# A change to a kernel

A Trainium2 kernel in Tile. Each change is traced through the code before it is run; then its result is given, and at the end why.

## The inputs

From the reference program:

~~~python
D_MODEL = 1024
BATCH = 1
SEQ = 1024
DEPTH = 1
GRID_W = 64
CTX_LEN = 256
D_MIX = D_MODEL
SSD_WIDTH = D_MIX // 2
SSD_HEADDIM = 64
SSD_HEADS = SSD_WIDTH // SSD_HEADDIM
SSD_GROUPS = 2
HEADS_PER_GROUP = SSD_HEADS // SSD_GROUPS
SSD_STATE = 128
SSD_CONV = 3
SSD_CHUNK = 128
XBC_WIDTH = SSD_WIDTH + 2 * SSD_GROUPS * SSD_STATE
FNET_WIDTH = D_MIX // 4
FNET_GROUPS = 4
FNET_GDIM = FNET_WIDTH // FNET_GROUPS
POOL_WINDOWS = (2, 4, 8, 16)
POOL_WIDTH = D_MIX // 4
POOL_GDIM = POOL_WIDTH // len(POOL_WINDOWS)
D_FF = 256 * ((8 * D_MODEL // 3 + 255) // 256)
FFN_CONV = 3
OFF_Z = 0
OFF_XBC = OFF_Z + SSD_WIDTH
OFF_DT = OFF_XBC + XBC_WIDTH
OFF_FNET = OFF_DT + 2 * SSD_HEADS
OFF_POOL = OFF_FNET + FNET_WIDTH
N_IN = OFF_POOL + POOL_WIDTH
ALPHA = (2.0 * DEPTH) ** 0.25
BETA = (8.0 * DEPTH) ** -0.25
EPS = 1e-6
kernel_name = "hybrid_ssd_fourier_pool_convffn_prefix"
~~~

The reference program's inputs, by name, type and shape:

~~~text
x: float32 [1, 1024, 1024]
c: float32 [1, 1024]
ctx: float32 [1, 256, 1024]
c_ctx: float32 [1024]
w_ada: float32 [1, 1024, 6144]
b_ada: float32 [1, 6144]
w_in: float32 [1, 1024, 2064]
ssd_conv_w: float32 [1, 3, 1024]
ssd_conv_b: float32 [1, 1024]
ssd_dt_bias: float32 [1, 2, 8]
ssd_a_log: float32 [1, 2, 8]
ssd_d: float32 [1, 8]
ssd_norm_w: float32 [1, 512]
fnet_w: float32 [1, 4, 64, 64]
pool_w: float32 [1, 4, 64, 64]
pool_scale: float32 [1, 256]
w_out: float32 [1, 1024, 1024]
ln1_g: float32 [1, 1024]
ln1_b: float32 [1, 1024]
ffn_w_up: float32 [1, 1024, 5632]
ffn_conv_w: float32 [1, 3, 3, 5632]
ffn_conv_b: float32 [1, 5632]
ffn_w_down: float32 [1, 2816, 1024]
ln2_g: float32 [1, 1024]
ln2_b: float32 [1, 1024]
~~~

## The kernel

This version passes the check below. Parts that the changes do not touch are left out, as marked.

~~~python
import math
from contextlib import ExitStack
import concourse.bass as bass
import concourse.tile as tile
from concourse import mybir
from concourse._compat import with_exitstack
F32 = mybir.dt.float32
F32R = mybir.dt.float32r
AF = mybir.ActivationFunctionType
ALU = mybir.AluOpType
PSUM = bass.MemoryType.PSUM
P = 128
D = 1024
T = 1024
NT = T // P
KD = D // P
NCTX = 256
DFF = 2816
NPAIR = DFF // P
ALPHA = 2.0 ** 0.25
EPS = 1e-6
def rev_ap(t, hi, n):
    a = t[:, hi : hi + 1]
    return bass.AP(a.tensor, a.offset, [list(a.ap[0]), [-1, n]])
@with_exitstack
# ... lines 26 to 30 left out
):
    nc = tc.nc
    V, S, G, TE = nc.vector, nc.scalar, nc.gpsimd, nc.tensor
    dbg = dbg or {}
    def dump(name, ap):
        if name in dbg:
            nc.sync.dma_start(dbg[name], ap)
    x, ctx_in = x[0], ctx_in[0]
    w_ada, b_ada, w_in, w_out = w_ada[0], b_ada, w_in[0], w_out[0]
    w_up, w_down = ffn_w_up[0], ffn_w_down[0]
    cp = ctx.enter_context(tc.tile_pool(name="cp", bufs=1))
    hp = ctx.enter_context(tc.tile_pool(name="hp", bufs=1))
    ps = ctx.enter_context(tc.tile_pool(name="ps", bufs=1, space=PSUM))
    sm = ctx.enter_context(tc.tile_pool(name="sm", bufs=2))
    qp = ctx.enter_context(tc.tile_pool(name="qp", bufs=1))
    slx = ExitStack()
    sl = slx.enter_context(tc.tile_pool(name="sl", bufs=1))
    def psa(name):
        return ps.tile([P, 1024], F32, tag="A", name=name, bufs=3)
    def psb(name):
        return ps.tile([P, 512], F32, tag="B", name=name, bufs=2)
    def qt(tag, name, shape=(P, 1024), dt=F32):
        return qp.tile(list(shape), dt, tag=tag, name=name)
    rings = {"raw": ("wr0", "wr1"), "W": ("W0", "W1"), "EM": ("EM0", "EM1"), "wp": ("w0", "w1")}
    turn = {}
    def ring(key, name, shape=(P, 1024), dt=F32):
        i = turn[key] = turn.get(key, -1) + 1
        return qt(rings[key][i % len(rings[key])], name, shape, dt)
    def half(tag, name, shape=(P, 512), dt=F32):
        return sl.tile(list(shape), dt, tag=tag, name=name, bufs=2)
    mat = cp.tile([P, 4, P], F32, name="mat")
    nc.sync.dma_start(mat, k_mat)
    ident, tri_f, tri_b, ones = mat[:, 0, :], mat[:, 1, :], mat[:, 2, :], mat[:, 3, :]
    prow = qt("q15", "prow", [P, P])
    V.memset(prow, 0.0)
    r0 = 0
    for src in (c, c_ctx, ssd_conv_w, ssd_conv_b, ssd_norm_w, pool_scale, b_ada[:, 0:2048]):
        v = src
        while len(v.shape) > 1 and v.shape[0] == 1:
            v = v[0]
        v = v.rearrange("t (r q) -> (t r) q", q=P) if len(v.shape) == 2 else v.rearrange("(r q) -> r q", q=P)
        n = v.shape[0]
        nc.sync.dma_start(prow[r0 : r0 + n, :], v)
        r0 += n
    tp = psb("prow_t")
    TE.transpose(tp[:, :P], prow, ident)
    col = cp.tile([P, 70], F32, name="col")
    V.tensor_copy(col, tp[:, :70])
    V.tensor_scalar(col[:, 62:70], col[:, 62:70], 1.0, None, op0=ALU.add)
    sil = cp.tile([P, KD, 32], F32, tag="sil", name="sil")
# ... lines 81 to 83 left out
    def cw(tap, tl):
        return col[:, 16 + tap * 8 + tl : 17 + tap * 8 + tl]
    def cb(tl):
        return col[:, 40 + tl : 41 + tl]
    def htile(tag, name):
        return hp.tile([P, KD, 512], F32R, tag=tag, name=name)
    def newton(r, v, n, name):
        t = sm.tile([P, n], F32, tag=f"rt{n}", name=f"{name}_t")
        V.tensor_tensor(t, r, r, op=ALU.mult)
        V.tensor_tensor(t, t, v, op=ALU.mult)
        V.tensor_scalar(t, t, -0.5, 1.5, op0=ALU.mult, op1=ALU.add)
        q = sm.tile([P, n], F32, tag=f"rq{n}", name=f"{name}_q")
        V.tensor_tensor(q, r, t, op=ALU.mult)
        return q
    def rstd(var, n, name, scale=1.0):
        v = sm.tile([P, n], F32, tag=f"rv{n}", name=f"{name}_v")
        V.tensor_scalar(v, var, scale, EPS, op0=ALU.mult, op1=ALU.add)
        s = sm.tile([P, n], F32, tag=f"rs{n}", name=f"{name}_s")
        S.activation(s, v, AF.Sqrt)
        r = sm.tile([P, n], F32, tag=f"rr{n}", name=f"{name}_r")
        V.reciprocal(r, s)
        return newton(r, v, n, name)
    def ln_stats(srcs, name):
        n = len(srcs)
        mv = sm.tile([P, n, 2], F32, tag=f"bmv{n}", name=f"{name}_mv")
        for i, src in enumerate(srcs):
            st = sm.tile([P, 2, 6], F32, tag="bst", name=f"{name}_st{i}")
            for j in range(2):
                V.bn_stats(st[:, j, :], src[:, j * 512 : (j + 1) * 512])
            V.bn_aggr(mv[:, i, :], st)
        r = rstd(mv[:, :, 1], n, name)
        nmr = sm.tile([P, n], F32, tag=f"nmr{n}", name=f"{name}_nmr")
        V.scalar_tensor_tensor(nmr, mv[:, :, 0], -1.0, r, op0=ALU.mult, op1=ALU.mult)
        return mv[:, :, 0], r, nmr
    def mod_transpose(xns, c0, name):
        n = len(xns)
        w, kk = n * P, 8 // n
        pt = psa(name)
        for k in range(kk):
            for i, xn in enumerate(xns):
                TE.transpose(pt[:, k * w + i * P : k * w + i * P + P], xn[:, (c0 + k) * P : (c0 + k + 1) * P], ident)
        return pt
    def mod_split(pt, n, c0, sc, sh, hi, lo, tmps, lo_eng):
        w, kk = n * P, 8 // n
        per = 512 // w
        for h in range(2):
            k0 = c0 + h * per
            tmp = tmps()
            a = hi(k0, k0 + per)
            for k in range(per):
                src = pt[:, (h * per + k) * w : (h * per + k + 1) * w]
                S.activation(a[:, k, :], src, AF.Identity, bias=sh(k0 + k), scale=sc(k0 + k))
                V.tensor_scalar(tmp[:, k * w : k * w + w], src, sc(k0 + k), sh(k0 + k), op0=ALU.mult, op1=ALU.add)
            lo_eng().tensor_tensor(lo(k0, k0 + per), tmp[:, 0:512].rearrange("p (k n) -> p k n", n=w), a.bitcast(F32),
                                   op=ALU.subtract)
    def cycle(*items):
        st = [-1]
        def nxt():
            st[0] += 1
            return items[st[0] % len(items)]
        return nxt
    def split(raw, hi, lo, eng=None):
        S.activation(hi, raw, AF.Identity)
        (eng or G).tensor_tensor(lo, raw, hi.bitcast(F32), op=ALU.subtract)
    ZW = 264
    def wraw(name):
        return ring("raw", name, [P, 4, ZW])
    wtags = cycle(("wh0", "wl0"), ("wh1", "wl1"))
    def wblock(c0, name, tags=None):
        raw = wraw(f"{name}_r")
        rv = raw[:].rearrange("p a b -> p (a b)")[:, 0:1024].rearrange("p (k n) -> p k n", n=P)
        nc.sync.dma_start(rv, w_in[:, c0 : c0 + P].rearrange("(k p) n -> p k n", p=P))
        th, tl = tags or wtags()
        wh, wl = qt(th, f"{name}_h", [P, KD, P], F32R), qt(tl, f"{name}_l", [P, KD, P], F32R)
        split(rv, wh[:], wl[:])
        return wh, wl
    def zload(j, q):
        raw = wraw(f"zb{j}{q}_r")
        rows = w_in[q * 512 : (q + 1) * 512, :].rearrange("(k p) n -> p k n", p=P)
        if j == 0:
            nc.sync.dma_start(raw[:, :, 0:16], rows[:, :, 1536:1552])
            nc.sync.dma_start(raw[:, :, 16:ZW], rows[:, :, 0:248])
        else:
            nc.sync.dma_start(raw, rows[:, :, 248:512])
        return raw
    def zsplit(j, q, raw, tags):
        wh, wl = qt(tags[0], f"zb{j}{q}_h", [P, 4, ZW], F32R), qt(tags[1], f"zb{j}{q}_l", [P, 4, ZW], F32R)
        split(raw[:], wh[:], wl[:])
        return wh, wl
    xr = {}
    def load_x(t):
        xr[t] = qt(f"q{t}", f"xr{t}")
        nc.sync.dma_start(xr[t], x[t * P : (t + 1) * P, :])
    wa = {}
    watag = cycle(*(f"q{i}" for i in range(8, 14)))
    def load_wa(hf, kk):
        wa[hf, kk] = qt(watag(), f"wa{hf}{kk}", [P, 2, 512])
        src = w_ada[kk * P : (kk + 1) * P, 0:2048].rearrange("p (s n) -> p s n", s=2)
        nc.sync.dma_start(wa[hf, kk], src[:, :, hf * 512 : hf * 512 + 512])
    zb = {}
    for t in range(4):
        load_x(t)
    zr = [zload(0, q) for q in range(2)]
    for kk in range(KD):
        load_wa(0, kk)
    for q in range(2):
        zb[0, q] = zsplit(0, q, zr[q], wtags())
    for kk in range(KD):
        load_wa(1, kk)
    for t in range(4, 8):
        load_x(t)
    zr = [zload(1, q) for q in range(2)]
    for q in range(2):
        zb[1, q] = zsplit(1, q, zr[q], (f"X{2 * q}", f"X{2 * q + 1}"))
    ctxr = [qt(f"q{14 + a}", f"ctxr{a}") for a in range(2)]
    for a in range(2):
        nc.sync.dma_start(ctxr[a], ctx_in[a * P : (a + 1) * P, :])
    hh = [htile("H0", "hh0"), htile("H1", "hh1")]
    hl = [htile("H2", "hl0"), htile("H3", "hl1")]
    ada1 = sl.tile([P, 2, 8, 2], F32, name="ada1")
    def ada_half(hf):
        pm = psb(f"pm{hf}")
        for kk in range(KD):
            for s in range(2):
                TE.matmul(pm[32 * s : 32 * s + 32, :], sil[:, kk, :], wa[hf, kk][:, s, :], start=kk == 0,
                          stop=kk == KD - 1)
        arow = half("xw", f"arow{hf}")
        V.tensor_copy(arow[0:64, :], pm[0:64, :])
        pcol = psb(f"pcol{hf}")
        for q in range(4):
            TE.transpose(pcol[:, q * 64 : q * 64 + 64], arow[0:64, q * P : q * P + P], ident[0:64, 0:64])
        f = slice(hf * 4, hf * 4 + 4)
        pcv = pcol[:, 0:256].rearrange("p (q s j) -> p s q j", s=2, j=32)
        bias = col[:, 54:70].rearrange("p (s f) -> p s f", s=2)[:, :, f]
        V.tensor_tensor(ada1[:, :, f, :], pcv[:, :, :, 0:2], bias.unsqueeze(3).broadcast_to([P, 2, 4, 2]), op=ALU.add)
    tmps = cycle(lambda: half("xw", "ht"), lambda: half("bc", "ht"))
    def latents(gi, c0s):
        for c0 in c0s:
            pt = mod_transpose([xr[4 * gi + i] for i in range(4)], c0, f"h{gi}_{c0}")
            mod_split(pt, 4, c0, lambda k: ada1[:, 1, k, 0:1], lambda k: ada1[:, 0, k, 0:1],
                      lambda a, b: hh[gi][:, a:b, :], lambda a, b: hl[gi][:, a:b, :], lambda: tmps()(),
                      cycle(G, V, G))
    def norm(dst, src, mu, r, nmr, i, eng):
        if eng is S:
            S.activation(dst, src, AF.Identity, bias=nmr[:, i : i + 1], scale=r[:, i : i + 1])
        else:
            eng.tensor_scalar(dst, src, mu[:, i : i + 1], r[:, i : i + 1], op0=ALU.subtract, op1=ALU.mult)
    st = ln_stats([xr[t] for t in range(4)], "ln1_0")
    for i in range(4):
        norm(xr[i], xr[i], *st, i, V)
    def d3(name):
        return sl.tile([P, 10, 16], F32, name=name)
    dtr = sl.tile([P, 10, 16], F32, tag="dtr", name="dtr")
    zs = nc.dram_tensor("z_scratch", [T, 512], F32, kind="Internal").ap()
    def dt_perm(ap):
        return ap.rearrange("p (d g h) -> p d g h", d=2, g=2)
    def dt_out(tl):
        return dtr[:, tl, :].rearrange("p (g d h) -> p d g h", d=2, g=2)
    def zmm(pt, j, t, k, first, last):
        wh, wl = zb[j, k // 4]
        ah = hh[t // 4][:, k, (t % 4) * P : (t % 4 + 1) * P]
        al = hl[t // 4][:, k, (t % 4) * P : (t % 4 + 1) * P]
        for i, (a, b) in enumerate(((ah, wh), (ah, wl), (al, wh))):
            TE.matmul(pt[:, j * 512 : j * 512 + ZW], a, b[:, k % 4, :], start=first and i == 0, stop=last and i == 2)
    def z_out(t, pt):
        V.tensor_copy(dt_out(t), dt_perm(pt[:, 0:16]))
        zst = ring("EM", f"zst{t}", [P, 512])
        S.activation(zst[:, 0:248], pt[:, 16:ZW], AF.Silu)
        S.activation(zst[:, 248:512], pt[:, 512 : 512 + ZW], AF.Silu)
        nc.sync.dma_start(zs[t * P : (t + 1) * P, :], zst)
    ada_half(0)
    latents(0, (0, 2))
    ada_half(1)
    latents(0, (4, 6))
    st = ln_stats([xr[t] for t in range(4, 8)], "ln1_1")
    for i in range(4):
        norm(xr[4 + i], xr[4 + i], *st, i, S if i % 2 else V)
    for t in range(4):
        pt = psa(f"pz{t}")
        for j in range(2):
            for k in range(KD):
                zmm(pt, j, t, k, k == 0, k == KD - 1)
        z_out(t, pt)
    latents(1, (0, 2, 4, 6))
    hch = [qt(f"q{8 + i}", f"hch{i}", [P, 4, NCTX], F32R) for i in range(2)]
    hcl = [qt(f"q{10 + i}", f"hcl{i}", [P, 4, NCTX], F32R) for i in range(2)]
    st = ln_stats([ctxr[0], ctxr[1]], "ln1_2")
    for i in range(2):
        norm(ctxr[i], ctxr[i], *st, i, S if i % 2 else V)
    adar = nc.dram_tensor("ada_scratch", [32, P], F32, kind="Internal").ap()
    aacc = {}
    ptags = [("W0", "W1", "q1", "q2", "q3")[i % 5] for i in range(10)]
    ptags += [("W0", "W1", "X0", "X1", "X2", "X3")[i % 6] for i in range(22)]
    def ada_piece(i):
        j, kk, q = i // 16, (i % 16) // 2, i % 2
        o = 2048 + j * 2048 + q * 1024
        if i % 16 < 2:
# ... lines 281 to 283 left out
        t = qt(ptags[i], f"wad{i}")
        nc.sync.dma_start(t, w_ada[kk * P : (kk + 1) * P, o : o + 1024])
        av = aacc[j, q][:]
        if i % 2:
            S.activation(t, t, AF.Identity, scale=sil[:, kk, 0:1])
            G.tensor_tensor(av, av, t, op=ALU.add)
        else:
            V.scalar_tensor_tensor(av, t, sil[:, kk, 0:1], av, op0=ALU.mult, op1=ALU.add)
    def ada_rows(j):
        pt = psb(f"pada{j}")
        arw = half("xw", f"arw{j}")
        for b in range(4):
            TE.matmul(pt[32 * b : 32 * b + 32, :], ones[:, 0:32], aacc[j, b // 2][:, (b % 2) * 512 : (b % 2) * 512 + 512],
                      start=True, stop=True)
        S.copy(arw, pt)
        for b in range(4):
            nc.sync.dma_start(adar[j * 16 + b * 4 : j * 16 + b * 4 + 4, :].rearrange("(o a) b -> o (a b)", o=1),
                              arw[32 * b : 32 * b + 1, :])
    npiece = [0]
    def pieces(n):
        for _ in range(n):
            if npiece[0] < 32:
                ada_piece(npiece[0])
                npiece[0] += 1
    for t in range(4, 8):
        pt = psa(f"pz{t}")
        for j in range(2):
            for k in range(KD):
                zmm(pt, j, t, k, k == 0, k == KD - 1)
        z_out(t, pt)
        pieces(2)
    wnext = wblock(512 + 4 * P, "wx4", ("q12", "q13"))
    for c0 in (0, 4):
        pt = mod_transpose(ctxr, c0, f"hc_{c0}")
        mod_split(pt, 2, c0, lambda k: ada1[:, 1, k, 1:2], lambda k: ada1[:, 0, k, 1:2],
                  lambda a, b: hch[a // 4][:, a % 4 : a % 4 + b - a, :], lambda a, b: hcl[a // 4][:, a % 4 : a % 4 + b - a, :],
                  lambda: tmps()(), cycle(G, V))
    def proj_feat(w, pt, mids=()):
        mids = list(mids)
        wh, wl = w
        for k in range(KD):
            for i, (a, b) in enumerate(((wh, hh), (wh, hl), (wl, hh))):
                for q in range(2):
                    TE.matmul(pt[:, q * 512 : q * 512 + 512], a[:, k, :], b[q][:, k, :],
                              start=k == 0 and i == 0, stop=k == KD - 1 and i == 2)
            if k % 2 == 1 and mids:
                for f in mids.pop(0):
                    f()
    def proj_ctx(whk, wlk, pt):
        i = 0
        for k in range(KD):
            ch_, cl_ = hch[k // 4][:, k % 4, :], hcl[k // 4][:, k % 4, :]
            for a, b in ((whk(k), ch_), (whk(k), cl_), (wlk(k), ch_)):
                TE.matmul(pt[:, 0:NCTX], a, b, start=i == 0, stop=i == 23)
                i += 1
    def dt_ctx():
        pt = psb("pdtc")
        proj_ctx(lambda k: zb[0, k // 4][0][:, k % 4, 0:P], lambda k: zb[0, k // 4][1][:, k % 4, 0:P], pt)
        dct = half("xw", "dct", [P, NCTX])
        V.tensor_copy(dct[0:16, :], pt[0:16, 0:NCTX])
        return dct
    par = sl.tile([P, 40], F32, name="par")
    nc.sync.dma_start(par[:, 0:16], ssd_dt_bias[0].rearrange("d h -> (d h)").partition_broadcast(P))
    nc.sync.dma_start(par[:, 16:32], ssd_a_log[0].rearrange("d h -> (d h)").partition_broadcast(P))
    nc.sync.dma_start(par[:, 32:40], ssd_d[0].partition_broadcast(P))
    dcol = par[:, 32:40]
    pe = sl.tile([P, 2, 17], F32, name="pe")
    nc.sync.dma_start(pe, k_pool)
    parp = sl.tile([P, 32], F32, name="parp")
# ... lines 353 to 355 left out
    def b10(ap):
        return ap.unsqueeze(1).broadcast_to([P, 10, 16])
    dtv, etot, ecs, ncs = (d3(n) for n in ("dtv", "etot", "ecs", "ncs"))
    nea = sl.tile([P, 16], F32, name="nea")
    wdec = sl.tile([P, 10, 16], F32, name="wdec")
    scr = nc.dram_tensor("cs_scratch", [P, P], F32, kind="Internal").ap()
    dts = {}
    def dsel(ap, d):
        return ap.rearrange("p (t d h) -> p t d h", d=2, h=4)[:, :, d, :]
    def dv(t, tl, d):
        return t[:, tl, :].rearrange("p (g d h) -> p g d h", g=2, d=2)[:, :, d, :]
    def decay_a(dct):
        for j in range(2):
            pt = psb(f"pdct{j}")
            TE.transpose(pt[:, 0:16], dct[0:16, j * P : (j + 1) * P], ident[0:16, 0:16])
            V.tensor_copy(dt_out(8 + j), dt_perm(pt[:, 0:16]))
        dtmp = qt("q15", "dtmp", [P, 6, 10, 16])
        dt1, dt2, dt3, dA, cs, tot = (dtmp[:, i] for i in range(6))
        V.tensor_tensor(dtr, dtr, b10(parp[:, 0:16]), op=ALU.add)
        V.tensor_scalar(dt1, dtr, -1.0, None, op0=ALU.mult)
        V.tensor_tensor(dt1, dt1, dtr, op=ALU.min)
        S.activation(dt1, dt1, AF.Exp)
        S.activation(nea, parp[:, 16:32], AF.Exp)
        V.tensor_scalar(dt2, dt1, 2.0, None, op0=ALU.add)
        V.reciprocal(dt3, dt2)
        V.tensor_tensor(dt1, dt1, dt3, op=ALU.mult)
        V.tensor_tensor(dt2, dt1, dt1, op=ALU.mult)
# ... lines 383 to 385 left out
        V.scalar_tensor_tensor(dt3, dt3, 1.0, dt1, op0=ALU.add, op1=ALU.mult)
        V.tensor_scalar(dtr, dtr, 0.0, None, op0=ALU.max)
        V.scalar_tensor_tensor(dtv, dt3, 2.0, dtr, op0=ALU.mult, op1=ALU.add)
# ... lines 389 to 391 left out
    def decay_b():
        dAf = dts["dA"].rearrange("p t n -> p (t n)")
        cs, tot = dts["cs"], dts["tot"]
        pt = psb("pcs")
        TE.matmul(pt[:, 0:160], tri_f, dAf, start=True, stop=True)
        TE.matmul(pt[:, 160:320], tri_b, dAf, start=True, stop=True)
# ... lines 398 to 405 left out
        V.tensor_tensor(wdec, tot, cs, op=ALU.subtract)
        S.activation(wdec, wdec, AF.Exp)
        V.tensor_tensor(wdec, wdec, dtv, op=ALU.mult)
        V.tensor_tensor(dv(wdec, 8, 0), dv(wdec, 8, 0), dv(etot, 9, 0), op=ALU.mult)
        V.tensor_tensor(dv(wdec, 9, 1), dv(wdec, 9, 1), dv(etot, 8, 1), op=ALU.mult)
    def decay_c():
        csf = dts["cs"].rearrange("p t n -> p (t n)")
        pt = psb("pcsT")
        TE.transpose(pt[:, 0:P], csf[:, 0:128], ident)
        csT = half("xw", "csT", [P, P])
        V.tensor_copy(csT, pt[:, 0:P])
        nc.sync.dma_start(scr, csT)
    blocks = [("B", 4), ("C", 6), ("B", 5), ("C", 7), ("x", 0), ("x", 1), ("x", 2), ("x", 3)]
    bT, cT, btok, xtok = [None] * 2, [None] * 2, [None] * 2, [None] * 4
    btc = sl.tile([P, 2, 256], F32, name="btc")
    xtc = [None]
    def xch(ch):
        return xtok[ch // 2][:, ch % 2, :]
    def conv1d(pt, n, tl, acc):
        S.activation(acc[:, 0:n], pt[:, 0:n], AF.Identity, bias=cb(tl), scale=cw(1, tl))
        V.scalar_tensor_tensor(acc[:, 1:n], pt[:, 0 : n - 1], cw(0, tl), acc[:, 1:n], op0=ALU.mult, op1=ALU.add)
        V.scalar_tensor_tensor(acc[:, 0 : n - 1], pt[:, 1:n], cw(2, tl), acc[:, 0 : n - 1], op0=ALU.mult, op1=ALU.add)
        S.activation(acc[:, 0:n], acc[:, 0:n], AF.Silu)
    def block_a(bi, w, mids):
        kind, tl = blocks[bi]
        pt = psa(f"px{tl}")
        proj_feat(w, pt, mids)
        if kind == "B":
            dst = bT[tl - 4] = qt(f"q{tl - 4}", f"bT{tl}")
        elif kind == "C":
            dst = cT[tl - 6] = qt(f"q{tl - 4}", f"cT{tl}")
        else:
            dst = qt(f"q{6 + tl % 2}", f"cv{tl}")
        acc = None
# ... lines 440 to 469 left out
    ms = nc.dram_tensor("m_scratch", [NT, P, 1024], F32, kind="Internal").ap()
    def chunk_pre(ch, g):
# ... lines 472 to 475 left out
        E, U = eu[:, 0], eu[:, 1]
        gt = sl.tile([P, 2, P], F32, tag="gt", name=f"gt{ch}{g}")
# ... lines 478 to 493 left out
        G.tensor_tensor(U, U, E, op=ALU.mult)
# ... lines 495 to 497 left out
    def pre(n):
        return [lambda a=pres.pop(0): chunk_pre(*a) for _ in range(min(n, len(pres)))]
    dct = [None]
    def dtc():
        dct[0] = dt_ctx()
# ... lines 503 to 516 left out
    ss = nc.dram_tensor("s_scratch", [NT, P, 2, 512], F32, kind="Internal").ap()
    def xweight(eng, src, tl, d, name):
        xw = half("xw", name, [P, 2, 256])
        eng.tensor_tensor(xw[:].rearrange("p g (h q) -> p g h q", q=64),
                          src.rearrange("p (g h q) -> p g h q", g=2, q=64),
                          dv(wdec, tl, d).unsqueeze(3).broadcast_to([P, 2, 4, 64]), op=ALU.mult)
        return xw
    stag = [cycle("q6", "q7"), cycle("q12", "q13")]
    state = [None, None]
    def init_state(d):
        pt = psb(f"pinit{d}")
        xw = [xweight(V if j else G, xtc[0][:, j, :], 8 + j, d, f"xwc{d}{j}") for j in range(2)]
        for g in range(2):
            for j in range(2):
                TE.matmul(pt[:, g * 256 : g * 256 + 256], btc[:, j, g * P : g * P + P], xw[j][:, g, :],
                          start=j == 0, stop=j == 1)
        state[d] = qt(stag[d](), f"st{d}_0", [P, 2, 256])
        S.copy(state[d], pt[:].rearrange("p (g n) -> p g n", g=2))
        nc.sync.dma_start(ss[7 * d][:, d, :], state[d][:].rearrange("p g n -> p (g n)"))
# ... lines 536 to 538 left out
        pt = psb(f"pst{d}_{ch}")
        for g in range(2):
            TE.matmul(pt[:, g * 256 : g * 256 + 256], btok[g][:, ch, :], xw[:, g, :], start=True, stop=True)
        dst, src = qt(stag[d](), f"st{d}_{n + 1}", [P, 2, 256]), state[d]
# ... lines 543 to 548 left out
    def steps(n):
        return [lambda: state_step(n, 0), lambda: state_step(n, 1)]
    PQW = [None]
    def four_weights():
        pq = qt("q15", "PQW", [P, 768])
        G.memset(pq, 0.0)
        PQ = pq[:, 0:512].rearrange("p (j q n) -> p j q n", j=2, q=2)
# ... lines 556 to 560 left out
        pt = psb("pPQ")
# ... lines 562 to 565 left out
        for j in range(2):
            for g in range(2):
                r = slice(g * 64, g * 64 + 64)
                V.tensor_copy(PQ[r, j, :, r], pt[r, j * 128 : j * 128 + 128].rearrange("p (q d) -> p q d", q=2))
        for gi in range(4):
            r = slice((gi % 2) * 64, (gi % 2) * 64 + 64)
            nc.sync.dma_start(pw[r, gi // 2, r], pool_w[0, gi])
        PQW[0] = (PQ, pw)
    def four_fold(j, f, tag):
# ... lines 575 to 583 left out
        ex = sm.tile([P, 4], F32, tag="fex", name=f"fex{j}")
# ... lines 585 to 589 left out
    def four_chan(j, feo, ex):
        PQ = PQW[0][0]
        ftt = qt("q6", f"ft{j}")
        ft = ftt[:].rearrange("p (n q d) -> p n q d", q=2, d=P)
        for h in range(2):
            pt = psb(f"pft{j}{h}")
            for n in range(2):
                for q in range(2):
# ... lines 598 to 600 left out
            S.copy(ftt[:, h * 512 : h * 512 + 512], pt)
        pt = psb(f"pex{j}")
        TE.matmul(pt[:, 0:2], PQ[:, j, 0, :], ex[:, 0:2], start=True, stop=True)
        yx = sm.tile([P, 3], F32, tag="fyx", name=f"fyx{j}")
# ... lines 605 to 607 left out
    def four_dft(j, y):
        ft, yx = fts[j]
        py = psa(f"py{j}")
        for nt in range(4):
            tab = ring("W", f"dft{j}{nt}", [P, 2, 512])
            nc.sync.dma_start(tab, k_dft[:, nt])
            for q in range(2):
# ... lines 615 to 617 left out
        def strided(ap, first, step, n):
            a = ap[:, first : first + 1]
            return bass.AP(a.tensor, a.offset, [list(a.ap[0]), [step, n]])
        for par_ in range(2):
            sc = yx[:, 0:1] if par_ == 0 else yx[:, 2:3]
            V.scalar_tensor_tensor(strided(y, par_, 2, 256), strided(py, par_, 2, 256), sc, strided(yo, par_, 2, 256),
                                   op0=ALU.add, op1=ALU.add)
            n = 255 if par_ == 0 else 256
            k1 = 510 if par_ == 0 else 511
            V.scalar_tensor_tensor(strided(y, 1024 - k1, 2, n), strided(py, k1, -2, n), sc, strided(yo, k1, -2, n),
                                   op0=ALU.add, op1=ALU.subtract)
        V.tensor_copy(y[:, 512:513], yx[:, 1:2])
    W = T + 32
    def proj_p(j, w, mids):
        pt = psa(f"pp{j}")
        proj_feat(w, pt, mids)
        t = qt(f"q{8 + j}", f"pT{j}", [P, W])
        G.memset(t[:, 0:16], 0.0)
        G.memset(t[:, T + 16 : W], 0.0)
        S.copy(t[:, 16 : T + 16], pt)
        return t
    def pool_sums(j, p):
        def wt(name):
            return ring("W", f"{name}_{j}", [P, W])
        s2, s4 = wt("s2"), wt("s4")
        V.tensor_tensor(s2[:, 1:W], p[:, 1:W], p[:, 0 : W - 1], op=ALU.add)
        up = slice(64, P)
        if j == 0:
            V.tensor_tensor(s4[up, 2 : W - 1], s2[up, 3:W], s2[up, 1 : W - 2], op=ALU.add)
            sums = (s2, s4)
        else:
            V.tensor_tensor(s4[:, 2 : W - 1], s2[:, 3:W], s2[:, 1 : W - 2], op=ALU.add)
            s8 = wt("s8")
# ... lines 651 to 662 left out
    def pool_mix(j, p):
        pw = PQW[0][1]
        pt = psa(f"ppool{j}")
        for q in range(2):
            TE.matmul(pt[:, q * 512 : q * 512 + 512], pw[:, j, :], p[:, 16 + q * 512 : 528 + q * 512], start=True,
                      stop=True)
        S.activation(p[:, 0:T], pt, AF.Identity, scale=col[:, 52 + j : 53 + j])
    zzt = cycle(*(["bc"]))
    yT = [None] * 4
    ytag = {2: "q0", 3: "q12", 1: "q13", 0: "q7"}
    lastc = [None]
    loads = {}
    def chunk_load(ch):
        M = ring("EM", f"M{ch}", [P, 8, P])
        nc.sync.dma_start(M[:].rearrange("p a b -> p (a b)"), ms[ch])
        st = ring("S", f"S{ch}", [P, 2, 512])
        nc.sync.dma_start(st, ss[ch])
        zz = half("bc", f"z{ch}")
        nc.sync.dma_start(zz, zs[ch * P : (ch + 1) * P, :])
        loads[ch] = M, st, zz
    rings["S"] = ("q10", "q11")
    rings["t1"] = ("q4", "q5")
    def chunk_y(ch):
        l = slice(ch * P, ch * P + P)
        xt = xch(ch)
        M, st, zz = loads[ch]
        y = half("xw", f"y{ch}")
        G.tensor_tensor(y[:].rearrange("p (h q) -> p h q", q=64), xt.rearrange("p (h q) -> p h q", q=64),
                        dcol.unsqueeze(2).broadcast_to([P, 8, 64]), op=ALU.mult)
        po = psa(f"po{ch}")
        for g in range(2):
            for d in range(2):
                TE.matmul(po[:, (g * 2 + d) * 256 : (g * 2 + d) * 256 + 256], cT[g][:, l],
                          st[:, d, g * 256 : g * 256 + 256], start=True, stop=True)
        pd = psb(f"pd{ch}")
        for i in range(8):
            TE.matmul(pd[:, i * 64 : i * 64 + 64], M[:, i, :], xt[:, i * 64 : i * 64 + 64], start=True, stop=True)
        t1 = ring("t1", f"t1_{ch}", [P, 2, 2, 256])
        V.tensor_tensor(t1[:].rearrange("p g d (h q) -> p (g d h) q", q=64), po[:].rearrange("p (a q) -> p a q", q=64),
                        ecs[:, ch, :].unsqueeze(2).broadcast_to([P, 16, 64]), op=ALU.mult)
        yv = y[:].rearrange("p (g n) -> p g n", g=2)
        V.tensor_tensor(y, y, pd, op=ALU.add)
        for d in range(2):
            G.tensor_tensor(yv, yv, t1[:, :, d, :], op=ALU.add)
        V.tensor_tensor(y, y, zz, op=ALU.mult)
        ssq = sm.tile([P, 2], F32, tag="ss", name=f"ss{ch}")
        for g in range(2):
            S.activation(zz[:, g * 256 : g * 256 + 256], y[:, g * 256 : g * 256 + 256], AF.Square,
                         accum_out=ssq[:, g : g + 1])
        v = sm.tile([P, 2], F32, tag="sv", name=f"sv{ch}")
        V.tensor_scalar(v, ssq, 1.0 / 256.0, EPS, op0=ALU.mult, op1=ALU.add)
        r = sm.tile([P, 2], F32, tag="sr", name=f"sr{ch}")
        S.activation(r, v, AF.Ln)
        S.activation(r, r, AF.Exp, scale=-0.5)
        r = newton(r, v, 2, f"ssn{ch}")
        V.tensor_tensor(yv, yv, r.unsqueeze(2).broadcast_to([P, 2, 256]), op=ALU.mult)
        return ch, y
    def chunk_out(ch, y):
        py = psb(f"pyt{ch}")
        for k in range(4):
            TE.transpose(py[:, k * P : k * P + P], y[:, k * P : k * P + P], ident)
        if yT[ch // 2] is None:
            yT[ch // 2] = qt(ytag[ch // 2], f"yT{ch // 2}", [P, 4, 256])
        V.tensor_tensor(yT[ch // 2][:, :, (ch % 2) * P : (ch % 2) * P + P], py[:].rearrange("p (k n) -> p k n", n=P),
                        col[:, 48:52].unsqueeze(2).broadcast_to([P, 4, P]), op=ALU.mult)
    def Y(i):
        def f():
            if i < NT:
                cur = chunk_y(order[i])
            if i > 0:
                chunk_out(*lastc[0])
            if i < NT:
                lastc[0] = cur
            if i + 2 < NT:
                chunk_load(order[i + 2])
        return f
# ... lines 739 to 741 left out
    w, wnext = wnext, wblock(1552 + P, "wf1")
    pf = psa("pf0")
    proj_feat(w, pf, [rest[0:1], [lambda: block_b(*prev)], [lambda: init_state(0)], [lambda: init_state(1)] + rest[1:2]])
    f0 = four_fold(0, pf, "q14")
    w, wnext = wnext, wblock(1808, "wp0")
    pf = psa("pf1")
    proj_feat(w, pf, [steps(0) + rest[2:3], steps(1), steps(2) + rest[3:], steps(3)])
    chunk_load(order[0])
# ... lines 750 to 754 left out
    pool_sums(0, p0)
    p1 = proj_p(1, wnext, [[Y(1)], [lambda: four_dft(0, f0[0])], [Y(2)], []])
    four_chan(1, *f1)
    Y(3)()
    pool_sums(1, p1)
    four_dft(1, f1[0])
    Y(4)()
    pool_mix(0, p0)
    Y(5)()
    Y(6)()
    pool_mix(1, p1)
    Y(7)()
    Y(8)()
    wotag = [("wh0", "wl0"), ("wh1", "wl1"), ("X2", "X3"), ("q6", "q15"), ("q4", "q5"), ("X0", "X1"), ("q10", "q11"),
             ("q2", "q3")]
    KO = (4, 0, 1, 2, 3, 6, 5, 7)
    rings["wraw"] = ("wr0", "wr1", "W0", "W1")
    wo = {}
    for i, k in enumerate(KO):
        raw = ring("wraw", f"wor{k}")
        nc.sync.dma_start(raw, w_out[k * P : (k + 1) * P, :])
        wo[k] = qt(wotag[i][0], f"woh{k}", dt=F32R), qt(wotag[i][1], f"wol{k}", dt=F32R)
        split(raw[:], wo[k][0][:], wo[k][1][:], V if i % 2 else G)
    yh, yl = [None, None], [None, None]
    leng = cycle(G, V)
    for q in (1, 0):
        yh[q], yl[q] = htile(f"H{q}", f"yh{q}"), htile(f"H{2 + q}", f"yl{q}")
        for pr in (2 * q, 2 * q + 1):
            s = slice((pr % 2) * 256, (pr % 2) * 256 + 256)
            split(yT[pr][:], yh[q][:, 0:4, s], yl[q][:, 0:4, s], leng())
        for i, yy in enumerate((f0[0], f1[0], p0, p1)):
            split(yy[:, q * 512 : q * 512 + 512], yh[q][:, 4 + i, :], yl[q][:, 4 + i, :], leng())
    for j in range(2):
        dump(f"yh{j}", yh[j][:].bitcast(F32)); dump(f"yl{j}", yl[j][:].bitcast(F32))
    slx.close()
    post = ctx.enter_context(tc.tile_pool(name="post", bufs=1, reuse_waits="tile"))
    g1b = qt("EM0", "g1b")
    nc.sync.dma_start(g1b, adar[0:8, :].rearrange("a b -> (a b)").partition_broadcast(P))
    lng = qt("EM1", "ln1g")
    nc.sync.dma_start(lng, ln1_g[0].partition_broadcast(P))
    lnb = post.tile([P, D], F32, tag="p1", name="ln1b")
    nc.sync.dma_start(lnb, ln1_b[0].partition_broadcast(P))
    a2r = post.tile([16, P], F32, tag="p2", name="a2r")
    nc.sync.dma_start(a2r, adar[8:24, :])
    xatag = ("q7", "q13", "q9", "q8", "q1", "q14", "q12", "q0")
    xa = [None] * NT
    xnc = cycle(lambda n: qt("W0", n), lambda n: qt("W1", n), lambda n: post.tile([P, D], F32, tag="p0", name=n))
    def out_mm(pt, t, k, first, last):
        q = t // 4
        a = yh[q][:, k, (t % 4) * P : (t % 4 + 1) * P]
        b = yl[q][:, k, (t % 4) * P : (t % 4 + 1) * P]
        for i, (u, v) in enumerate(((a, wo[k][0]), (a, wo[k][1]), (b, wo[k][0]))):
            for nb in range(2):
                TE.matmul(pt[:, nb * 512 : nb * 512 + 512], u, v[:, nb * 512 : nb * 512 + 512],
                          start=first and i == 0, stop=last and i == 2)
    def out_tiles(ts):
        for t in ts:
            xa[t] = qt(xatag[t], f"xa{t}")
            nc.sync.dma_start(xa[t], x[t * P : (t + 1) * P, :])
        pts = [psa(f"pout{t}") for t in ts]
        for i, k in enumerate(KO):
            for t, pt in zip(ts, pts):
                out_mm(pt, t, k, i == 0, i == KD - 1)
        for t, pt in zip(ts, pts):
            z = xnc()(f"z{t}")
            V.tensor_tensor(z, pt, g1b, op=ALU.mult)
            V.scalar_tensor_tensor(xa[t], xa[t], ALPHA, z, op0=ALU.mult, op1=ALU.add)
    def post1(ts):
        st = ln_stats([xa[t] for t in ts], f"pn1_{ts[0]}")
        for i, t in enumerate(ts):
            norm(xa[t], xa[t], *st, i, S)
            G.tensor_tensor(xa[t], xa[t], lng, op=ALU.mult)
            (G if i == 0 else V).tensor_tensor(xa[t], xa[t], lnb, op=ALU.add)
        st = ln_stats([xa[t] for t in ts], f"ln2_{ts[0]}")
        xns = []
        for i, t in enumerate(ts):
            xn = xnc()(f"xn{t}")
            norm(xn, xa[t], *st, i, S)
            xns.append(xn)
        return xns
    h2h, h2l = [None, None], [None, None]
    rings["ht2"] = ("wr0", "wr1")
    def post2(ts, xns):
        q = ts[0] // 4
        if h2h[q] is None:
            h2h[q], h2l[q] = htile(f"H{q}", f"h2h{q}"), htile(f"H{2 + q}", f"h2l{q}")
        o = (min(ts) % 4) * P
        xs = [xn for _, xn in sorted(zip(ts, xns), key=lambda a: a[0])]
        for c0 in (0, 4):
            pt = mod_transpose(xs, c0, f"h2_{ts[0]}_{c0}")
            mod_split(pt, 2, c0, lambda k: ada2[:, 8 + k : 9 + k], lambda k: ada2[:, k : k + 1],
                      lambda a, b: h2h[q][:, a:b, o : o + 2 * P], lambda a, b: h2l[q][:, a:b, o : o + 2 * P],
                      lambda: ring("ht2", "h2t"), lambda: G)
    out_tiles((7, 6, 5))
    n76 = post1((7, 6))
    pt = psb("pa2")
    TE.transpose(pt[:, 0:16], a2r, ident[0:16, 0:16])
    ada2 = cp.tile([P, 16], F32, name="ada2")
    V.tensor_copy(ada2[:, 0:8], pt[:, 0:8])
    V.tensor_scalar(ada2[:, 8:16], pt[:, 8:16], 1.0, None, op0=ALU.add)
    out_tiles((4,))
    n54 = post1((5, 4))
    out_tiles((3,))
    post2((7, 6), n76)
    out_tiles((2,))
    n32 = post1((3, 2))
    post2((5, 4), n54)
    out_tiles((1, 0))
    n10 = post1((1, 0))
    post2((3, 2), n32)
    NCT = 2 * NPAIR
    chan = [(n // 2) + (n % 2) * NPAIR for n in range(NCT)]
    utags = cycle(("wh0", "wl0"), ("wh1", "wl1"))
    def up_weights(n):
        ct = chan[n]
        raw = ring("ht2", f"wur{ct}", [P, KD, P])
        nc.sync.dma_start(raw, w_up[:, ct * P : (ct + 1) * P].rearrange("(k p) n -> p k n", p=P))
        th, tl = utags()
        wh, wl = qt(th, f"wuh{ct}", [P, KD, P], F32R), qt(tl, f"wul{ct}", [P, KD, P], F32R)
        split(raw[:], wh[:], wl[:])
        return wh, wl
    cvtag = cycle("p0", "p1", "p2")
    def cvt(name, shape=(P, T)):
        return post.tile(list(shape), F32, tag=cvtag(), name=name)
    ffc = cp.tile([P, 440], F32, tag="sil", name="ffc")
    ffr = post.tile([110, 4, P], F32, tag="p2", name="ffr")
# ... lines 881 to 885 left out
    g2b = post.tile([P, D], F32, tag="p3", name="g2b")
    nc.sync.dma_start(g2b, adar[24:32, :].rearrange("a b -> (a b)").partition_broadcast(P))
    taps = [(dy, dx) for dy in (-1, 0, 1) for dx in (-1, 0, 1) if (dy, dx) != (0, 0)]
    units = []
    seen = set()
    def down_unit(u):
        group, t, nb = u
        pt = psb(f"pdn{group[0][0]}_{t}_{nb}")
        n = 3 * len(group)
        i = 0
        s = slice(nb * 512, nb * 512 + 512)
        for _, gh, gl, wh, wl in group:
# ... lines 898 to 901 left out
        if (t, nb) in seen:
            V.tensor_tensor(xa[t][:, s], xa[t][:, s], pt, op=ALU.add)
        else:
            V.scalar_tensor_tensor(xa[t][:, s], xa[t][:, s], ALPHA, pt, op0=ALU.mult, op1=ALU.add)
            seen.add((t, nb))
    def conv2d(pt, ct, parts=1):
# ... lines 908 to 911 left out
        for h in range(parts):
# ... lines 913 to 915 left out
            for dy, dx in taps:
                w = (dy + 1) * 3 + dx + 1
                r0, r1 = max(a, -dy), min(b, 16 - max(0, dy))
                c0, c1 = max(0, -dx), 64 - max(0, dx)
                dst = av[:, r0:r1, c0:c1]
                V.scalar_tensor_tensor(dst, pv[:, r0 + dy : r1 + dy, c0 + dx : c1 + dx],
                                       ffc[:, w * 44 + ct : w * 44 + ct + 1], dst, op0=ALU.mult, op1=ALU.add)
        return acc
    gtags = [("X0", "X1", "X2", "X3"), ("q2", "q3", "q4", "q5"), ("q6", "q10", "q11", "q15"), ("EM0", "EM1", "W0", "W1")]
    def up_half(pt, w, q):
        for k in range(KD):
            for j, (a, b) in enumerate(((w[0], h2h), (w[0], h2l), (w[1], h2h))):
                TE.matmul(pt[:, q * 512 : q * 512 + 512], a[:, k, :], b[q][:, k, :],
                          start=k == 0 and j == 0, stop=k == KD - 1 and j == 2)
    wu = {0: up_weights(0), 1: up_weights(1)}
    first = [psa("pu_0"), psa("pu_1")]
    for n in range(2):
        up_half(first[n], wu[n], 1)
    pt = psb("pffc")
    for j in range(4):
        TE.transpose(pt[:, j * 110 : j * 110 + 110], ffr[:, j, :], ident[0:110, 0:110])
    V.tensor_copy(ffc, pt[:, 0:440])
    post2((1, 0), n10)
    for q in range(2):
        dump(f"h2h{q}", h2h[q][:].bitcast(F32)); dump(f"h2l{q}", h2l[q][:].bitcast(F32))
    HOLD = NCT - 4
    group, queue, acc_v = [], [], None
    for n in range(NCT):
# ... lines 944 to 947 left out
        if n < 2:
            pt = first[n]
            up_half(pt, w, 0)
        else:
            pt = psa(f"pu{ct}")
            for k in range(KD):
                for j, (a, b) in enumerate(((w[0], h2h), (w[0], h2l), (w[1], h2h))):
                    for q in range(2):
                        TE.matmul(pt[:, q * 512 : q * 512 + 512], a[:, k, :], b[q][:, k, :],
                                  start=k == 0 and j == 0, stop=k == KD - 1 and j == 2)
                if k % 2 == 1 and units and n < HOLD + 0:
                    down_unit(units.pop(0))
        parts = 2 if n == NCT - 1 else 1
        acc = conv2d(pt, ct, parts)
        units.extend(queue)
# ... lines 963 to 968 left out
        for h in range(parts):
# ... lines 970 to 972 left out
            split(acc[:, s], gh[:, s], gl[:, s])
        raw = ring("ht2", f"wdr{i}")
        nc.sync.dma_start(raw, w_down[i * P : (i + 1) * P, :])
        G.tensor_tensor(raw, raw, g2b, op=ALU.mult)
# ... lines 977 to 987 left out
    for u in queue:
        down_unit(u)
        _, t, nb = u
# ... lines 991 to 995 left out
        else:
            sc = cvt(f"lnsc{t}")
            acc2 = sm.tile([P, 2], F32, tag="lnacc", name=f"lnacc{t}")
            S.activation(sc, z, AF.Identity, accum_out=acc2[:, 0:1])
            nmu = sm.tile([P, 1], F32, tag="nmu", name=f"nmu{t}")
# ... lines 1001 to 1003 left out
            nmr = sm.tile([P, 1], F32, tag="nmr1", name=f"nmr{t}")
            V.tensor_tensor(nmr, nmu, r, op=ALU.mult)
        S.activation(z, z, AF.Identity, bias=nmr, scale=r)
        G.tensor_tensor(z, z, lng, op=ALU.mult)
# ... lines 1008 to 1038 left out
_INS = ["x", "c", "ctx", "c_ctx", "w_ada", "b_ada", "w_in", "ssd_conv_w", "ssd_conv_b", "ssd_dt_bias", "ssd_a_log",
        "ssd_d", "ssd_norm_w", "fnet_w", "pool_w", "pool_scale", "w_out", "ln1_g", "ln1_b", "ffn_w_up", "ffn_conv_w",
        "ffn_conv_b", "ffn_w_down", "ln2_g", "ln2_b"]
_CONSTS = ["k_mat", "k_dft", "k_c64", "k_pool"]
_OUTS = [((1, T, D), "float32")]
def kernel(**inputs):
# ... lines 1045 to 1052 left out
    for name in _INS + _CONSTS:
        a = _np.ascontiguousarray(cst[name] if name in cst else inputs[name])
        arrays[f"in_{name}_dram"] = a
        args.append(nc.dram_tensor(f"in_{name}_dram", a.shape, _mybir.dt.from_np(a.dtype), kind="ExternalInput").ap())
    for i, (shape, dtype) in enumerate(_OUTS):
        dt = _mybir.dt.from_np(_np.dtype(dtype))
        args.append(nc.dram_tensor(f"out_{i}_dram", shape, dt, kind="ExternalOutput").ap())
# ... lines 1060 to 1065 left out
~~~

## The check

Each version is built for the chip and then run in the instruction-level simulator with its race detector on. The run must end, and the outputs must be finite and agree with the reference within bounds. A version can fail by a data race, a semaphore race, a deadlock, NaN or inf, wrong values, a read of memory that it has not written, or a refusal by the build. The simulator fills memory that was never written with NaN and refuses most reads of bytes that still belong to an earlier tile. Tile gives a tile its slot at its first write; tiles of one tag take their slots in the order in which the code first writes them, while other ready work may be reordered; a deadlock over slots is found when the kernel is built.

## Change 1, to the kernel above

~~~diff
--- before.py
+++ after.py
@@ -46,9 +46,9 @@
     slx = ExitStack()
     sl = slx.enter_context(tc.tile_pool(name="sl", bufs=1))
     def psa(name):
-        return ps.tile([P, 1024], F32, tag="A", name=name, bufs=3)
+        return ps.tile([P, 1024], F32, tag="A", name=name, bufs=2)
     def psb(name):
-        return ps.tile([P, 512], F32, tag="B", name=name, bufs=2)
+        return ps.tile([P, 512], F32, tag="B", name=name, bufs=4)
     def qt(tag, name, shape=(P, 1024), dt=F32):
         return qp.tile(list(shape), dt, tag=tag, name=name)
     rings = {"raw": ("wr0", "wr1"), "W": ("W0", "W1"), "EM": ("EM0", "EM1"), "wp": ("w0", "w1")}
@@ -770,9 +770,12 @@
     KO = (4, 0, 1, 2, 3, 6, 5, 7)
     rings["wraw"] = ("wr0", "wr1", "W0", "W1")
     wo = {}
+    g1b = qt("EM0", "g1b")
+    nc.sync.dma_start(g1b, adar[0:8, :].rearrange("a b -> (a b)").partition_broadcast(P))
     for i, k in enumerate(KO):
         raw = ring("wraw", f"wor{k}")
         nc.sync.dma_start(raw, w_out[k * P : (k + 1) * P, :])
+        (G if i % 2 else V).tensor_tensor(raw, raw, g1b, op=ALU.mult)
         wo[k] = qt(wotag[i][0], f"woh{k}", dt=F32R), qt(wotag[i][1], f"wol{k}", dt=F32R)
         split(raw[:], wo[k][0][:], wo[k][1][:], V if i % 2 else G)
     yh, yl = [None, None], [None, None]
@@ -788,8 +791,6 @@
         dump(f"yh{j}", yh[j][:].bitcast(F32)); dump(f"yl{j}", yl[j][:].bitcast(F32))
     slx.close()
     post = ctx.enter_context(tc.tile_pool(name="post", bufs=1, reuse_waits="tile"))
-    g1b = qt("EM0", "g1b")
-    nc.sync.dma_start(g1b, adar[0:8, :].rearrange("a b -> (a b)").partition_broadcast(P))
     lng = qt("EM1", "ln1g")
     nc.sync.dma_start(lng, ln1_g[0].partition_broadcast(P))
     lnb = post.tile([P, D], F32, tag="p1", name="ln1b")
@@ -816,9 +817,7 @@
             for t, pt in zip(ts, pts):
                 out_mm(pt, t, k, i == 0, i == KD - 1)
         for t, pt in zip(ts, pts):
-            z = xnc()(f"z{t}")
-            V.tensor_tensor(z, pt, g1b, op=ALU.mult)
-            V.scalar_tensor_tensor(xa[t], xa[t], ALPHA, z, op0=ALU.mult, op1=ALU.add)
+            V.scalar_tensor_tensor(xa[t], xa[t], ALPHA, pt, op0=ALU.mult, op1=ALU.add)
     def post1(ts):
         st = ln_stats([xa[t] for t in ts], f"pn1_{ts[0]}")
         for i, t in enumerate(ts):
@@ -845,14 +844,14 @@
             mod_split(pt, 2, c0, lambda k: ada2[:, 8 + k : 9 + k], lambda k: ada2[:, k : k + 1],
                       lambda a, b: h2h[q][:, a:b, o : o + 2 * P], lambda a, b: h2l[q][:, a:b, o : o + 2 * P],
                       lambda: ring("ht2", "h2t"), lambda: G)
-    out_tiles((7, 6, 5))
+    out_tiles((7, 6))
     n76 = post1((7, 6))
     pt = psb("pa2")
     TE.transpose(pt[:, 0:16], a2r, ident[0:16, 0:16])
     ada2 = cp.tile([P, 16], F32, name="ada2")
     V.tensor_copy(ada2[:, 0:8], pt[:, 0:8])
     V.tensor_scalar(ada2[:, 8:16], pt[:, 8:16], 1.0, None, op0=ALU.add)
-    out_tiles((4,))
+    out_tiles((5, 4))
     n54 = post1((5, 4))
     out_tiles((3,))
     post2((7, 6), n76)
~~~

### Trace

1. The diff, hunk by hunk.
 - Hunk 1: tag "A" ([P,1024] F32, 4 KiB per partition, two banks) goes from 3 slots to 2. Tag "B" ([P,512], one bank) goes from 2 slots to 4.
 - Hunk 2: `g1b` (tag EM0, loaded from `adar[0:8]`) moves before the `w_out` loop. Each `wor{k}` (wr0, wr1, W0, W1) is multiplied in place by `g1b`, alternating V and G.
 - Hunk 3: the old `g1b` allocation after `slx.close()` goes.
 - Hunk 4: `z` (W0, W1, p0 through `xnc`) and its multiply go. The STT now reads `pt` in PSUM directly.
 - Hunk 5: `out_tiles((7, 6, 5))` becomes `(7, 6)`, and `(4,)` becomes `(5, 4)`.

2. PSUM space. Before: 3 × 2 + 2 × 1 = 8 banks. After: 2 × 2 + 4 × 1 = 8 banks. The Trainium skill's PSUM page gives 8 banks of 2 KiB per partition, so the allocation fits exactly.

3. Is `g1b` filled before its first read? `adar` is written by `ada_rows`, whose `arw` DMAs cover four rows per `b` of each `j`; rows 0 to 7 belong to j = 0. The calls to `ada_rows` sit in left-out lines. The load precedes the multiply in the code, and Tile tracks both tiles. EM0's earlier users in the printed lines are `zst`, and M tiles loaded by `chunk_load`. The last M is read in Y(7), before this point, so the wait for the slot has producers that can finish. Nothing in Y(7) needs `w_out`, so this closes.

4. The new multiply: `(G if i % 2 else V).tensor_tensor(raw, raw, g1b, op=ALU.mult)`. Both operands are SBUF F32 [P,1024], legal for G and V. For i = 0, V multiplies wr0 and then S reads it for `hi` and G subtracts for `lo`. For i = 1, G multiplies wr1 and V subtracts. Those are tracked cross-engine dependencies on one tile. For i = 4 the ring returns to wr0, after the reads of i = 0. Algebra: (y · W)·g over columns n equals y · (W·g), since `g1b` varies along the free dimension, which is the output column of `w_out` rows. Values agree apart from rounding, and the high/low split is taken after scaling.

5. The STT with PSUM input: `V.scalar_tensor_tensor(xa[t], xa[t], ALPHA, pt, ...)`. It has one SBUF tensor and one PSUM tensor, so at most one comes from PSUM. The same form stands in `down_unit`. `pt` spans two banks as the removed `tensor_tensor` did. Legal.

6. Does the `xnc` rotation still work without `z`? The sequence is xn7 W0, xn6 W1, xn5 p0, xn4 W0, xn3 W1, xn2 p0, xn1 W0, xn0 W1. xn4 waits for xn7's transposes in `post2((7, 6))`, which comes later in the code. Does that form a cycle? `post2((7, 6))` needs A slots after pout5, pout4 and pout3. Those are released by STTs on `xa`, which need no xn tile. So the wait for xn4 can end. xn2 waits for xn5, read in `post2((5, 4))`; xn0 waits for xn3, read in `post2((3, 2))`. Neither reader depends on the waiting tile. No cycle here.

7. The A slots in the middle of the kernel. In `p1 = proj_p(1, wnext, [[Y(1)], [four_dft], [Y(2)], []])`, `pp1` stays open while `po`, `py0` and the next `po` come and go. That is one held slot plus one transient at a time: each `po` is read into `t1`, and `py0` is read into `y`, without needing pp1. Two slots serve this shape. Tiles inside `block_a` and `chunk_pre` are partly left out and are not judged.

8. The A slots in the output projection. `out_tiles((7, 6))` writes pout7 and pout6 interleaved over k: two open at once. `(5, 4)` takes two, `(3,)` and `(2,)` one, `(1, 0)` two. A count of two suffices. The former triple was the only printed list of three, and hunk 5 removes it.

9. The A slots at the start of the FFN. The lines are:
 `first = [psa("pu_0"), psa("pu_1")]`, then
 `up_half(first[n], wu[n], 1)` for n = 0, 1, then
 `post2((1, 0), n10)`.
 By hand: `up_half(first[0], wu[0], 1)` writes pu_0 columns 512 to 1023, its first write, so pu_0 takes A slot x. The same for pu_1 takes slot y. It reads `h2h[1]` and `h2l[1]`, which the earlier post2 calls on tiles 7 to 4 filled. Both slots are now occupied.
 Next, `post2((1, 0), n10)` calls `mod_transpose(xs, 0, "h2_1_0")`, whose `pt = psa(name)` is a third A tile. Its first transpose needs the slot of pu_0 or of pu_1.

10. Can pu_0 be released before that transpose? A tile is released after all its accessors. pu_0's remaining accessors are in the loop at n = 0: `pt = first[n]`, `up_half(pt, w, 0)`, then `conv2d(pt, ct, parts)`. `up_half(..., 0)` reads `b[0][:, k, :]`, that is all 512 columns of `h2h[0]` and `h2l[0]`. Columns 256 to 511 come from `post2((3, 2), n32)`, with o = 256. Columns 0 to 255 come from `post2((1, 0), n10)`, with o = 0. Those writes are `S.activation(a[:, k, :], src, ...)` and the `lo` subtraction, whose source is tile h2_1_0 itself.
 So h2_1_0 waits for pu_0's release, the release waits for `up_half(first[0], w, 0)`, and that waits for h2_1_0. The same ring closes through pu_1, which needs `h2h[0]` at n = 1.

11. Could reordering break the ring? Tiles of one tag are first written in code order, so h2_1_0 cannot go before pu_0 and pu_1. Even for other ready work, no printed access lets pu_0 finish without `h2h[0]`'s low columns. With the former three slots, h2_1_0 and then h2_1_4 used the third slot, which hunk 1 took away. The B slots are a different tag and cannot serve it. The left-out lines 944 to 947 lie after `post2((1, 0))` and cannot remove pu_0's dependency on the printed `up_half(pt, w, 0)`.

12. Weighing. Hunks 2 to 5 show legal operands, ordered accesses and unchanged mathematics. The reduction of tag "A" to two slots leaves three tiles needed together at `first` and `post2((1, 0))`. That is a cycle on every schedule, and it is found while the slots are assigned at build, before any value can be computed. The forecast is a deadlock over the A slots.

Verdict before the run: it deadlocks (chance of passing: 3 in 100).

### Result

The version deadlocked.

~~~text
DeadlockException: Deadlock detected!
Tile h2_1_0_4191 (needed by I-4192, InstMatmult from kernel.py::124) is waiting for a slot of tag 'A' of pool 'ps' (bufs=2); all of that tag's slots are held by pu_0_4135, pu_1_4136.
If the tiles on a line above must be live at the same time, raise bufs= for their tag or give some of them another tag.
  line 1059, in kernel: with _tile.TileContext(nc) as tc:
~~~

## Trying a fix

Steps 9 to 11 found this ring: h2_1_0 waits for a slot of tag 'A' (bufs=2), and pu_0 and pu_1 hold both. The repair keeps bufs=2 and opens only pu_0 early, leaving one slot for post2((1, 0), n10); n = 1 joins the ordinary path.

~~~diff
--- before.py
+++ after.py
@@ -928,7 +928,6 @@
                           start=k == 0 and j == 0, stop=k == KD - 1 and j == 2)
     wu = {0: up_weights(0), 1: up_weights(1)}
-    first = [psa("pu_0"), psa("pu_1")]
-    for n in range(2):
-        up_half(first[n], wu[n], 1)
+    first = [psa("pu_0")]
+    up_half(first[0], wu[0], 1)
     pt = psb("pffc")
     for j in range(4):
@@ -945,5 +944,5 @@
             wu[n + 1] = up_weights(n + 1)
         w = wu.pop(n)
-        if n < 2:
+        if n < 1:
             pt = first[n]
             up_half(pt, w, 0)
~~~

pu_0 holds one A slot while h2_1_0 and then h2_1_4 pass through the other, since mod_split reads each without pu_0. At n = 1 the ordinary branch does both halves, with units still empty. PSUM stays at 8 banks, and every earlier A tile already found a slot. The left-out loop lines could still use first[1], which is unlikely; wrong values or a later fault are small remaining risks. A pass is expected. Chance of passing: 90 in 100.

The patched version passed the check.

The pass confirms that one early A tile leaves room for `h2_1_0` and `h2_1_4`, and that no left-out line needs `first[1]`, where the forecast had guessed; the patched version was not run on a chip. The patch cures the fault and keeps two A slots, four B slots and the folded `g1b`. It gives up the early half of `pu_1`. The hunks were not tested singly.

## Why change 1 failed

The deciding rule is that a tile keeps its slot until its last accessor, and tiles of one tag take slots in code order, so an accumulation begun early holds its slot through whatever its remaining matmuls wait for. The order of the slots is stated under "The check", and the message names the two tiles that still hold theirs. Before the change, `bufs=3` left a slot free beside the two tiles in `first`, and the transposes of `post2((1, 0), n10)` passed through it in turn.

On a chip. The build stops while the instructions are being ordered, so no program exists and nothing reaches a chip.

The trace in hindsight. The forecast was right. Steps 9 and 10 decided it, and the ring they draw holds. Step 10 is wrong in one detail: the `lo` subtraction reads `tmp` and `a`, which are computed from h2_1_0, and not that tile itself. It still waits for the tile, so the ring stands. Recounted: 2 × 2 + 4 × 1 = 8 banks; the `xnc` order W0, W1, p0, W0, W1, p0, W0, W1; o = 256 for tiles 3 and 2, o = 0 for tiles 1 and 0. Step 3 leaned on left-out calls of `ada_rows`, and step 7 left `block_a` and `chunk_pre` unjudged. The patched version leaves those places as change 1 had them and passes the check, so they build with two A slots and the folded `g1b` reads valid rows there. Reading alone could not settle them from the printed lines.

To carry over. When a change lowers `bufs` of a tag, count the tiles of that tag open at every place where a tile is begun early and finished later. Where they fill all the slots, check whether the remaining accesses of each wait for data that must first pass through another tile of the same tag.
